# Half-width loads of x and a column-first order for the first layer's transposes, with the start-up waits rearranged

A Trainium2 kernel in raw Bass, reviewed for correctness before it was run.

## The reference

~~~python
import math
import jax, jax.numpy as jnp
from jax import lax
import numpy as np
D_MODEL = 1024
BATCH = 1
SEQ = 256
DEPTH = 2
ATTN_HEADS = 8
HEAD_DIM = 64
ATTN_WIDTH = ATTN_HEADS * HEAD_DIM
CONV_GROUPS = 8
CONV_WIDTH = D_MODEL - ATTN_WIDTH
CONV_KERNEL = 31
MIX_IN = 3 * ATTN_WIDTH + 2 * CONV_WIDTH
ROPE_THETA = 10000.0
MOBA_BLOCK = 256
MOBA_TOPK = 3
MOBA_Q_CHUNK = 32
PEER_HEADS = 8
PEER_NKEYS = 128
PEER_EXPERTS = PEER_NKEYS * PEER_NKEYS
PEER_QDIM = 256
PEER_HALF = PEER_QDIM // 2
PEER_TOPK = 16
PEER_TOK_CHUNK = 128
DEEPNORM_ALPHA = (2 * DEPTH) ** 0.25
DEEPNORM_BETA = (8 * DEPTH) ** -0.25
LN_EPS = 1e-5
kernel_name = "hymba_moba_conformer_peer_deepnorm"
def layer_norm(x, g, b):
    xf = x.astype(jnp.float32)
    mu = jnp.mean(xf, axis=-1, keepdims=True)
    xc = xf - mu
    var = jnp.mean(xc * xc, axis=-1, keepdims=True)
    y = xc * lax.rsqrt(var + LN_EPS) * g.astype(jnp.float32) + b.astype(jnp.float32)
    return y.astype(x.dtype)
def rope_tables(S):
    pos = jnp.arange(S, dtype=jnp.float32)
    inv = jnp.power(ROPE_THETA, -jnp.arange(0, HEAD_DIM, 2, dtype=jnp.float32) / HEAD_DIM)
    ang = pos[:, None] * inv[None, :]
    return jnp.cos(ang), jnp.sin(ang)
def apply_rope(t, cos, sin):
    tf = t.astype(jnp.float32)
    half = HEAD_DIM // 2
    t1, t2 = tf[..., :half], tf[..., half:]
    out = jnp.concatenate([t1 * cos - t2 * sin, t2 * cos + t1 * sin], axis=-1)
    return out.astype(t.dtype)
def split_heads(t, B, S):
    return t.reshape(B, S, ATTN_HEADS, HEAD_DIM).transpose(0, 2, 1, 3)
def moba_attention(q, k, v):
    B, H, S, Dh = q.shape
    nb = -(-S // MOBA_BLOCK)
    sp = nb * MOBA_BLOCK
    pad = ((0, 0), (0, 0), (0, sp - S), (0, 0))
    kb = jnp.pad(k, pad).reshape(B, H, nb, MOBA_BLOCK, Dh)
    vb = jnp.pad(v, pad).reshape(B, H, nb, MOBA_BLOCK, Dh)
    k_mean = jnp.mean(kb.astype(jnp.float32), axis=3)
    gate = jnp.einsum('bhsd,bhnd->bhsn', q.astype(jnp.float32), k_mean)
    q_blk = jnp.arange(S) // MOBA_BLOCK
    fully_past = jnp.arange(nb)[None, :] < q_blk[:, None]
    gate = jnp.where(fully_past, gate, -jnp.inf)
    n_sel = max(1, min(MOBA_TOPK, nb - 1))
    sel_score, sel_idx = lax.top_k(gate, n_sel)
    sel_valid = jnp.isfinite(sel_score)
    nc = S // MOBA_Q_CHUNK
    scale = HEAD_DIM ** -0.5
    b_ix = jnp.arange(B)[:, None, None, None]
    h_ix = jnp.arange(H)[None, :, None, None]
    def to_chunks(a):
        a = a.reshape(B, H, nc, MOBA_Q_CHUNK, *a.shape[3:])
        return jnp.moveaxis(a, 2, 0)
    def chunk_fn(args):
        q_c, idx_c, valid_c, start = args
        k_sel = kb[b_ix, h_ix, idx_c]
        v_sel = vb[b_ix, h_ix, idx_c]
        own = start // MOBA_BLOCK
        k_own = lax.dynamic_index_in_dim(kb, own, axis=2, keepdims=False)
        v_own = lax.dynamic_index_in_dim(vb, own, axis=2, keepdims=False)
        s_sel = jnp.einsum('bhqd,bhqrpd->bhqrp', q_c, k_sel,
                           preferred_element_type=jnp.float32) * scale
        s_sel = jnp.where(valid_c[..., None], s_sel, -jnp.inf)
        s_sel = s_sel.reshape(B, H, MOBA_Q_CHUNK, n_sel * MOBA_BLOCK)
        q_pos = start + jnp.arange(MOBA_Q_CHUNK)
        k_pos = own * MOBA_BLOCK + jnp.arange(MOBA_BLOCK)
        s_own = jnp.einsum('bhqd,bhpd->bhqp', q_c, k_own,
                           preferred_element_type=jnp.float32) * scale
        s_own = jnp.where(k_pos[None, :] <= q_pos[:, None], s_own, -jnp.inf)
        p = jax.nn.softmax(jnp.concatenate([s_sel, s_own], axis=-1), axis=-1).astype(v.dtype)
        p_sel = p[..., :n_sel * MOBA_BLOCK].reshape(B, H, MOBA_Q_CHUNK, n_sel, MOBA_BLOCK)
        p_own = p[..., n_sel * MOBA_BLOCK:]
        return (jnp.einsum('bhqrp,bhqrpd->bhqd', p_sel, v_sel)
                + jnp.einsum('bhqp,bhpd->bhqd', p_own, v_own))
    starts = jnp.arange(nc, dtype=jnp.int32) * MOBA_Q_CHUNK
    out = lax.map(chunk_fn, (to_chunks(q), to_chunks(sel_idx), to_chunks(sel_valid), starts))
    return jnp.moveaxis(out, 0, 2).reshape(B, H, S, Dh)
def conformer_conv(a, gate, w, b, g, beta):
    u = a * jax.nn.sigmoid(gate)
    u = lax.conv_general_dilated(u, w[:, None, :], window_strides=(1,),
                                 padding=[(CONV_KERNEL - 1, 0)],
                                 dimension_numbers=('NWC', 'WIO', 'NWC'),
                                 feature_group_count=CONV_WIDTH) + b
    return jax.nn.silu(layer_norm(u, g, beta))
def peer_ffn(x, w_q, sub_keys, u_tab, v_tab):
    B, S, D = x.shape
    q = (x @ w_q).reshape(B, S, PEER_HEADS, 2, PEER_HALF)
    s = jnp.einsum('bshcd,hckd->bshck', q, sub_keys, preferred_element_type=jnp.float32)
    top_s, top_i = lax.top_k(s, PEER_TOPK)
    comb = top_s[..., 0, :, None] + top_s[..., 1, None, :]
    comb = comb.reshape(B, S, PEER_HEADS, PEER_TOPK * PEER_TOPK)
    best_s, best_c = lax.top_k(comb, PEER_TOPK)
    i1 = jnp.take_along_axis(top_i[..., 0, :], best_c // PEER_TOPK, axis=-1)
    i2 = jnp.take_along_axis(top_i[..., 1, :], best_c % PEER_TOPK, axis=-1)
    expert = (i1 * PEER_NKEYS + i2).reshape(B, S, PEER_HEADS * PEER_TOPK)
    gates = jax.nn.softmax(best_s, axis=-1).reshape(B, S, PEER_HEADS * PEER_TOPK).astype(x.dtype)
    nc = S // PEER_TOK_CHUNK
    def to_chunks(a):
        a = a.reshape(B, nc, PEER_TOK_CHUNK, *a.shape[2:])
        return jnp.moveaxis(a, 1, 0)
    def chunk_fn(args):
        x_c, e_c, g_c = args
        u = u_tab[e_c]
        h = jax.nn.gelu(jnp.einsum('bcd,bced->bce', x_c, u), approximate=False)
        return jnp.einsum('bce,bced->bcd', g_c * h, v_tab[e_c])
    y = lax.map(chunk_fn, (to_chunks(x), to_chunks(expert), to_chunks(gates)))
    return jnp.moveaxis(y, 0, 1).reshape(B, S, D)
def setup_inputs(seed: int = 0) -> dict:
    key = jax.random.key(seed)
    ks = jax.random.split(key, 16)
    f32 = jnp.float32
    x = jax.random.normal(ks[0], (BATCH, SEQ, D_MODEL), f32)
    col_scale = jnp.concatenate([
        jnp.ones((2 * ATTN_WIDTH,), f32),
        jnp.full((ATTN_WIDTH,), DEEPNORM_BETA, f32),
        jnp.ones((2 * CONV_WIDTH,), f32)])
    w_in = jax.random.normal(ks[1], (DEPTH, D_MODEL, MIX_IN), f32) * D_MODEL ** -0.5 * col_scale
    conv_w = jax.random.normal(ks[2], (DEPTH, CONV_KERNEL, CONV_WIDTH), f32) * CONV_KERNEL ** -0.5
    conv_b = 0.01 * jax.random.normal(ks[3], (DEPTH, CONV_WIDTH), f32)
    conv_ln_g = 1.0 + 0.01 * jax.random.normal(ks[4], (DEPTH, CONV_WIDTH), f32)
    conv_ln_b = 0.01 * jax.random.normal(ks[5], (DEPTH, CONV_WIDTH), f32)
    w_out = jax.random.normal(ks[6], (DEPTH, D_MODEL, D_MODEL), f32) * D_MODEL ** -0.5 * DEEPNORM_BETA
    ln1_g = 1.0 + 0.01 * jax.random.normal(ks[7], (DEPTH, D_MODEL), f32)
    ln1_b = 0.01 * jax.random.normal(ks[8], (DEPTH, D_MODEL), f32)
    peer_wq = jax.random.normal(ks[9], (DEPTH, D_MODEL, PEER_HEADS * PEER_QDIM), f32) * D_MODEL ** -0.5
    peer_keys = jax.random.normal(ks[10], (DEPTH, PEER_HEADS, 2, PEER_NKEYS, PEER_HALF), f32) * PEER_HALF ** -0.5
    peer_u = jax.random.normal(ks[11], (DEPTH, PEER_EXPERTS, D_MODEL), f32) * D_MODEL ** -0.5
    peer_v = jax.random.normal(ks[12], (DEPTH, PEER_EXPERTS, D_MODEL), f32) * DEEPNORM_BETA
    ln2_g = 1.0 + 0.01 * jax.random.normal(ks[13], (DEPTH, D_MODEL), f32)
    ln2_b = 0.01 * jax.random.normal(ks[14], (DEPTH, D_MODEL), f32)
    return {"x": x, "w_in": w_in, "conv_w": conv_w, "conv_b": conv_b,
            "conv_ln_g": conv_ln_g, "conv_ln_b": conv_ln_b, "w_out": w_out,
            "ln1_g": ln1_g, "ln1_b": ln1_b, "peer_wq": peer_wq, "peer_keys": peer_keys,
            "peer_u": peer_u, "peer_v": peer_v, "ln2_g": ln2_g, "ln2_b": ln2_b}
def reference(x, w_in, conv_w, conv_b, conv_ln_g, conv_ln_b, w_out, ln1_g, ln1_b,
              peer_wq, peer_keys, peer_u, peer_v, ln2_g, ln2_b):
    B, S, _ = x.shape
    cos, sin = rope_tables(S)
    cuts = [ATTN_WIDTH, 2 * ATTN_WIDTH, 3 * ATTN_WIDTH, 3 * ATTN_WIDTH + CONV_WIDTH]
    for l in range(DEPTH):
        proj = x @ w_in[l]
        q, k, v, a, g = jnp.split(proj, cuts, axis=-1)
        q = apply_rope(split_heads(q, B, S), cos, sin)
        k = apply_rope(split_heads(k, B, S), cos, sin)
        attn = moba_attention(q, k, split_heads(v, B, S))
        attn = attn.transpose(0, 2, 1, 3).reshape(B, S, ATTN_WIDTH)
        conv = conformer_conv(a, g, conv_w[l], conv_b[l], conv_ln_g[l], conv_ln_b[l])
        mixed = jnp.concatenate([attn, conv], axis=-1) @ w_out[l]
        x = layer_norm(DEEPNORM_ALPHA * x + mixed, ln1_g[l], ln1_b[l])
        ffn = peer_ffn(x, peer_wq[l], peer_keys[l], peer_u[l], peer_v[l])
        x = layer_norm(DEEPNORM_ALPHA * x + ffn, ln2_g[l], ln2_b[l])
    return x
_drawn_inputs = setup_inputs
def setup_inputs(seed=0):
    import zlib
    import numpy as np
    out = dict(_drawn_inputs(seed))
    spreads = {}
    factors = {'conv_b': 2.841, 'conv_ln_g': 3.419, 'conv_ln_b': 3.476}
    for name, (base, spread) in spreads.items():
        noise = np.random.default_rng([zlib.crc32(name.encode()), seed]).standard_normal(out[name].shape)
        drawn = base * np.exp(spread * noise) if base else spread * noise
        out[name] = __import__('jax').numpy.asarray(drawn.astype(out[name].dtype))
    for name, factor in factors.items():
        out[name] = (out[name] * factor).astype(out[name].dtype)
    return out
~~~

## The kernel before

This version passed the check below.

Parts that the change does not touch are left out, as marked.

~~~python
from contextlib import ExitStack
import numpy as np
import concourse.bass as bass
from concourse import mybir
P = 128
SEQ, D, DEPTH = 256, 1024, 2
HEADS, DH = 8, 64
AW = HEADS * DH
CW = D - AW
TAPS = 31
PH, NK, TOPK = 8, 128, 16
HC = 2 * PH
ALPHA = (2 * DEPTH) ** 0.25
EPS = 1e-5
SCALE = DH ** -0.5
MASKED = -1e30
LOWEST = -3e38
TT = SEQ // P
KC = D // P
CT = CW // P
PAIRS = HEADS // 2
HALF = D // 2
# ... lines 23 to 28 left out
TILES = V0 + NK
RING = 4
HALF_TILES = U0 + NK - WQ0
UNITS = HALF_TILES // 2
RAW_RING, UNIT_SLOTS, UNIT_SEMS = 8, 8, 4
EARLY = 4
QP_BANKS = 3
BOUND_UNIT = 2.0 ** -26
LEAST = 2.0 ** -100
EXPONENT = 0x7F800000
LN_REACH = float(D) ** 0.5
HI_LEAD, LO_LEAD = 3, 2
WHI_LEAD, WLO_LEAD = 2, 1
GROUP = 8
GROUPS = SEQ // GROUP
GROUP_TILES = NK // 2 // GROUPS
TURN_GROUPS = RING // GROUP_TILES
TABLE_BLOCKS = 6
SHIFTS, SHIFTED = 4, 3
STRIP = P // SHIFTS
WINDOW = 288
TAP_STEPS = (2, 8, 8)
assert SHIFTS * TAP_STEPS[-1] == TAPS + 1
PE_SHARE = SHIFTS * TAP_STEPS[0]
REACH = [SHIFTS * (steps - 1) + SEQ for steps in TAP_STEPS]
assert max(REACH) + SHIFTS - 1 <= WINDOW
PER_CHUNK = TAPS + 3
TOTALS = CW // STRIP
DVE_TAPS = ((0, 0, 4, 3, 4, 4, 4, 3), (4, 6, 4, 6, 2, 0, 6, 4))
assert sum(map(sum, DVE_TAPS)) == 2 * TAPS - PE_SHARE
PROBS_RING = 4
TURNS = NK // RING
LAST = TURNS - 1
TOP_GROUPS = 4
AT_START, AT_NORM = (20, 4), (0, 44)
KEEP_X = 5
SCORE_GROUPS = HC // TOP_GROUPS
PAIR_HEADS = 2
EXP_TURN, CHOSEN_TURN = 11, 13
G_TURN = TURNS // 2
A_RESTS = ((1, 1, 1, 1), (1, 1, 1, 0)) * 4
B_RESTS = ((1, 1, 1, 1),) * 4
C_RESTS = (0, 1, 0, 1, 0, 1, 0, 1) * 2
MATCH_SUMS = 4
V_TILES = NK // 2
V_GROUPS = V_TILES // RING
V_TURN = TURNS - V_GROUPS
V_RAW_GROUPS, V_SLOTS = 3, 4
V_RAW = V_RAW_GROUPS * RING
V_AHEAD = 2
X_ADDED_AT = (5, 6)
PARTS = 2
GATE_UNIT = 2.0 ** 15
SEG = NK // 2
WIDE, NARROW = 4, 4
WIDE_SUMS = WIDE * TOPK
SUMS = WIDE_SUMS + (TOPK - WIDE) * NARROW
assert (WIDE + 1) * (NARROW + 1) > TOPK
DVE_STEPS = 431
class Signal:
    def __init__(self, ctx, nc, name, per_layer, unit=1, primed=0):
        self.sem = ctx.enter_context(nc.semaphore(name))
# ... lines 91 to 112 left out
def build(nc, x_in, stream, keys_t, conv_p, ln_p, rope, causal, x1_dram, out):
    f32, f32r, u32, bf16, f16 = (mybir.dt.float32, mybir.dt.float32r, mybir.dt.uint32,
                                 mybir.dt.bfloat16, mybir.dt.float16)
    ALU, ACT = mybir.AluOpType, mybir.ActivationFunctionType
    X = mybir.AxisListType.X
    ds = bass.ds
    ctx = ExitStack()
    with ctx:
# ... lines 121 to 245 left out
        bank = [ctx.enter_context(nc.psum_tensor(f"bank{n}", [P, 512], f32)) for n in range(8)]
# ... lines 247 to 269 left out
        squared, summed_ps = signal("unit_squared", UNITS), signal("unit_sum_ps", UNITS)
        bound_made = signal("unit_bound_made", UNITS)
        unit_made, back_made = signal("unit_made", UNITS), signal("unit_back_made", UNITS)
        sums_made = signal("bound_sums_made", 1)
        peaks_found, x_unit = signal("x_peaks_found", 2), signal("x_unit_made", 5)
        x_power = signal("x_power_made", 1)
        hi_done = signal("hi_done", TILES)
        lo_done = [signal(f"lo_done{j}", TILES // RING) for j in range(RING)]
        tile_used = signal("tile_used", TILES, primed=RING)
        x_loaded = [signal(f"x_loaded{t}", 1, 16) for t in range(TT)]
        consts_made = signal("consts_made", 1)
        pool_setup = signal("pool_setup", 1)
        x_ready = signal("x_ready", 2 * TT, primed=2 * TT)
        first_summed = signal("first_tokens_summed", 2)
        half_summed = signal("second_tokens_half_summed", 2)
        rope_in, ln1_in = signal("rope_in", 1, 16), signal("ln1_params_in", 2, 16)
        conv_in = signal("conv_params_in", 1, 16)
        keys_in = signal("keys_in", 1, 16)
        ln2_in = signal("ln2_params_in", 2, 16)
        xt_ps, xt_hi, xt_lo = signal("xt_ps", 8), signal("xt_hi", 8), signal("xt_lo", 8)
        sig_done, conv_u = signal("sigmoid_done", CT), signal("conv_u", CT)
        rotated, v_done = signal("rotated", 2 * TT), signal("v_done", TT)
        qk_ps, qk_done = signal("qk_t_ps", 4), signal("qk_t_done", 4)
        sc_ps = signal("scores_ps", HEADS)
        masks_made, eps_made = signal("masks_made", 3), signal("eps_made", 1)
        head_rows_made = signal("head_rows_made", 4)
        max_done, exp_done = signal("max_done", HEADS), signal("exp_done", 2 * HEADS)
# ... lines 297 to 325 left out
        whi_done, wlo_done = signal("w_hi_done", NK), signal("w_lo_done", NK)
        out_done = signal("out_done", 1, 16)
        act_held = ctx.enter_context(nc.semaphore("act_held"))
        pe_held = ctx.enter_context(nc.semaphore("pe_held"))
        dve_held = ctx.enter_context(nc.semaphore("dve_held"))
        pool_held = ctx.enter_context(nc.semaphore("pool_held"))
        dve_steps = ctx.enter_context(nc.semaphore("dve_steps"))
        def whole_number(column):
            return column.bitcast(mybir.dt.int32)
        def raw_of(f):
            return early_raw[:, f, :] if f < EARLY else raw_8[:, (f - EARLY) % RAW_RING, :]
        def raw_unit(q):
            first = 2 * q if 2 * q < EARLY else (2 * q - EARLY) % RAW_RING
            return (early_raw if 2 * q < EARLY else raw_8)[:, first:first + 2, :]
        def v_place(m):
            n = V0 + V_TILES + m
            return n, m // RING, n % RING
        def v_raw_of(m):
            return v_raw[:, m % V_RAW, :]
        def v_slot(g):
            return slice(g % V_SLOTS, g % V_SLOTS + 1)
        def v_accs(g):
            first = 0 if g % 2 else 4
            return [[bank[first + 2 * t + c] for c in range(2)] for t in range(TT)]
        def v_sum_bank(g):
            return bank[7 if g == 0 or g % 2 else 3][:, 0:2]
        def unit_bank(q):
            return bank[5 if q == 0 else 2 if q == 1 else 3][:, SEQ + q % 2:SEQ + q % 2 + 1]
# ... lines 354 to 356 left out
            before = 0 if 2 * q < EARLY else (q - EARLY // 2) // UNIT_SEMS
            return unit_loads(q)(layer, 2 * (before + 1))
        block = ctx.enter_context(nc.Block())
        @block.sync
        def _(sp):
            def load(turn, rows, j):
                sp.wait_ge(*lo_done[j](0, turn))
                sp.dma_start(raw[:, j, :], stream[ds((RING * rows + j) * P, P), :])\
                  .then_inc(*raw_in[j].one)
            sp.dma_start(raw[:, 0, :], stream[0:P, :]).then_inc(*raw_in[0].one)
            for t in range(TT):
                sp.dma_start(x[:, t, :], x_in[t * P:(t + 1) * P, :]).then_inc(*x_loaded[t].one)
            for j in range(1, RING):
                sp.dma_start(raw[:, j, :], stream[j * P:(j + 1) * P, :]).then_inc(*raw_in[j].one)
            turns = TILES // RING
            attn, conv = WO0 // RING, WO0 // RING + 1
            for layer in range(DEPTH):
                first = layer * turns
                if layer:
                    sp.wait_ge(*tile_used(layer - 1, TILES))
                sp.dma_start(conv_sb[:, :, :], conv_p[ds(layer * P, P), :]).then_inc(*conv_in.one)
                for s in range(SHIFTS):
                    column = (CT - SHIFTED) * PER_CHUNK + s
                    sp.dma_start(four_taps[s * STRIP:(s + 1) * STRIP, :, :],
                                 conv_p[ds(layer * P, P),
                                        column:column + SHIFTED * PER_CHUNK - SHIFTS]
                                 .rearrange("(b c) n -> c b n", c=STRIP))\
                      .then_inc(*four_taps_in.one)
                sp.dma_start(rope_sb[:, :, :, :], rope).then_inc(*rope_in.one)
                with sp.Fori(first + 1, first + attn) as turn:
                    for j in range(RING):
                        load(turn, turn, j)
# ... lines 389 to 391 left out
                for f in range(HALF_TILES):
                    n = WQ0 + f
                    if f == 0:
                        sp.wait_ge(*normed(layer, CT))
                        sp.wait_ge(*qk_ps(layer, 4))
                    elif EARLY <= f < EARLY + RING:
                        before = n - 2 * RING
                        sp.wait_ge(*lo_done[before % RING](layer, before // RING + 1))
                    elif EARLY + RING <= f < EARLY + RAW_RING:
                        sp.wait_ge(*tile_used(layer, n - 3 * RING + 1))
                    elif f >= EARLY + RAW_RING:
                        before = n - RAW_RING
                        sp.wait_ge(*lo_done[before % RING](layer, before // RING + 1))
                    sp.dma_start(raw_of(f), stream[ds((layer * TILES + n) * P, P), :])\
                      .then_inc(*unit_loads(f // 2).one)
                def load_v(m):
                    n = V0 + V_TILES + m
                    if m < V_RAW:
                        sp.wait_ge(*wlo_done(layer, 8 + RING * (m + 1)))
                    else:
                        sp.wait_ge(*lo_done[n % RING](layer, (n - V_RAW) // RING + 1))
                    sp.dma_start(v_raw_of(m), stream[ds((layer * TILES + n) * P, P), :])\
                      .then_inc(*v_in[m // 2 % (V_RAW // 2)].one)
# ... lines 415 to 425 left out
                if layer + 1 < DEPTH:
                    for j in range(RING):
                        before = V0 + V_TILES - RING + j
                        sp.wait_ge(*lo_done[j](layer, before // RING + 1))
                        sp.dma_start(raw[:, j, :], stream[ds(((layer + 1) * TILES + j) * P, P), :])\
                          .then_inc(*raw_in[j].one)
            for t in range(TT):
                for c in range(2):
                    cols = slice(c * HALF, (c + 1) * HALF)
                    sp.wait_ge(*x_ready(DEPTH - 1, 2 * t + c + 1))
                    sp.dma_start(out[t * P:(t + 1) * P, cols], x[:, t, cols])\
                      .then_inc(*out_done.one)
            sp.wait_ge(*out_done(0, 2 * TT))
        @block.gpsimd
        def _(pool):
# ... lines 441 to 443 left out
            nc.gpsimd.memset(tri_f[:, :], 0.0)
            nc.gpsimd.memset(ident[:, :], 0.0).then_inc(*pool_setup.one)
            pool.wait_ge(*pool_setup(0, 1))
            nc.gpsimd.affine_select(out=tri_f[:, :], in_=tri_f[:, :], compare_op=ALU.is_ge,
# ... lines 448 to 462 left out
            for layer in range(DEPTH):
# ... lines 464 to 531 left out
                for i in range(V_TURN - V_AHEAD, TURNS):
                    for j in range(RING):
                        if i < V_TURN:
                            w_rest(i, j)
                        else:
                            half_w_rest(RING * i + j)
                        g = i - (V_TURN - V_AHEAD) - 1
                        if j == 0 and 0 <= g < V_GROUPS:
                            v_scale(g)
        @block.scalar
        def _(act):
            act.wait_ge(*consts_made(0, 1))
            for _ in range(RING):
                act.sem_inc(gelu_done.sem, 1)
            for layer in range(DEPTH):
                def head(turn, j, following=False):
                    turn, j = turn + j // RING, j % RING
                    after = 0
                    if following:
                        after = (HALF_TILES + V_TILES) // RING
                    elif turn >= WQ0 // RING:
# ... lines 553 to 556 left out
                def slot_of(f):
                    return slice(f // 2 % UNIT_SLOTS, f // 2 % UNIT_SLOTS + 1)
                def half_head(f):
                    n = WQ0 + f
# ... lines 561 to 568 left out
                    nc.scalar.activation(unread[:, :, :], raw_unit(q), ACT.Square,
                                         accum_out=squares[:, q % 2:q % 2 + 1])\
                      .then_inc(*squared.one)
                def next_head(f):
                    if f < HALF_TILES:
                        half_head(f)
                    else:
                        head(0, WQ0 + f)
                def x_head(layer, done, t, c):
                    act.wait_ge(*xt_ps(layer, done + 2 * t + c + 1))
                    src = ring_banks[2 * t + c][:, :].rearrange("p (k t) -> p k t", k=4)
                    here = slice(4 * c, 4 * c + 4), 0, slice(t * P, (t + 1) * P)
                    if done:
                        act.wait_ge(*x_unit(layer, 4))
                        nc.scalar.activation(xt_half[:, here[0], here[1], here[2]], src, ACT.Copy,
                                             scale=x_peak[:, 5:6]).then_inc(*xt_hi.one)
                    else:
                        nc.scalar.activation(xt[:, here[0], here[1], here[2]], src, ACT.Copy)\
                          .then_inc(*xt_hi.one)
                def root(which, t):
                    act.wait_ge(*ln_meaned(layer, TT * which + t + 1))
                    nc.scalar.activation(ln_spare[:, :], res[:, t, :], ACT.Square,
                                         bias=ln_mean[:, t:t + 1],
                                         accum_out=ln_squares[:, t:t + 1])\
                      .then_inc(*ln_squared.one)
                    act.wait_ge(*ln_squared(layer, TT * which + t + 1))
                    nc.scalar.activation(ln_std[:, t:t + 1], ln_squares[:, t:t + 1], ACT.Sqrt,
                                         scale=1.0 / D, bias=eps[:, :]).then_inc(*ln_root.one)
                if layer == 0:
                    act.wait_ge(*eps_made(0, 1))
                if layer == 0:
                    head(0, AG0)
                    x_head(0, 0, 0, 0)
                x_head(layer, 0, 0, 1)
                x_head(layer, 0, 1, 0)
                x_head(layer, 0, 1, 1)
                for n in range(AG0 + (2 if layer else 1), AG0 + HI_LEAD):
                    head(0, n)
                def qk_transposed(c):
                    act.wait_ge(*qk_ps(layer, c + 1))
                    pairs = slice(2 * (c % 2), 2 * (c % 2) + 2)
                    src = acc_banks[c][:, :].rearrange("p (k t) -> p k t", k=2)
                    if c < 2:
                        act.wait_ge(*head_rows_made(0, 4))
# ... lines 613 to 879 left out
                for i in range(V_TURN, TURNS):
                    for j in range(RING):
                        v_window(i, j)
                nc.scalar.preload_act_table(ACT.Sqrt)
                root(1, 0)
                if layer + 1 < DEPTH:
                    head(0, TILES + AG0, True)
                    head(0, TILES + AG0 + 1, True)
                    x_head(layer + 1, 0, 0, 0)
                root(1, 1)
        @block.vector
        def _(dve):
            vec = nc.vector
            dve.wait_ge(*consts_made(0, 1))
            for n, half in enumerate((0, 0, 1, 0, 1)):
                vec.tensor_copy(key_block[:, n], iota[:, half * SEG:(half + 1) * SEG])\
                   .then_inc(*blocks_made.one)
            dve.wait_ge(*blocks_made(0, 5))
            for _ in range(2):
                dve.sem_inc(w_done.sem, 1)
            vec.memset(eps[:, :], EPS).then_inc(*eps_made.one)
            vec.memset(sums_of[:, :], BOUND_UNIT).then_inc(*sums_made.one)
            for e in range(2):
                for row in range(2):
                    vec.memset(head_rows[DH * row:DH * (row + 1), e:e + 1], float(e == row))\
                       .then_inc(*head_rows_made.one)
            vec.tensor_copy(ident_b[:, :], ident[:, :]).then_inc(*masks_made.one)
            vec.tensor_copy(ident_h[:, :], ident[:, :]).then_inc(*masks_made.one)
            vec.tensor_copy(tri[:, :], tri_f[:, :]).then_inc(*masks_made.one)
            for layer in range(DEPTH):
                step = Steps(dve, dve_steps, layer * DVE_STEPS, DVE_STEPS)
                def rest(turn, j):
                    turn, j = turn + j // RING, j % RING
                    dve.wait_ge(*hi_done(layer, RING * turn + (j + 1)))
                    vec.tensor_tensor(lo[:, j, :], raw[:, j, :], hi[:, j, :].bitcast(f32),
                                      ALU.subtract).then_inc(*lo_done[j].one)
                def bound_of(q):
                    dve.wait_ge(*summed_ps(layer, q + 1))
                    src = unit_bank(q)
                    slot = slice(q, q + 1)
                    vec.tensor_scalar(bound[:, slot].bitcast(u32), src.bitcast(u32), 1, EXPONENT,
                                      ALU.logical_shift_right, ALU.bitwise_and)\
                       .then_inc(*bound_made.one)
                def half_rest(f):
# ... lines 924 to 926 left out
                    vec.scalar_tensor_tensor(here[:, 1, :], raw_of(f), to_half[:, slot:slot + 1],
                                             here[:, 0, :], ALU.mult, ALU.subtract)\
                       .then_inc(*lo_done[n % RING].one)
                    if f % 2 == 0 and 2 <= f // 2 + 1 < UNITS:
                        bound_of(f // 2 + 1)
                    if f // 2 + 2 == UNITS and f % 2:
                        dve.wait_ge(*bound_made(layer, UNITS))
                        vec.tensor_reduce(w_unit[:, 2:3], bound[:, HC // 2:UNITS], X, ALU.max)\
# ... lines 935 to 950 left out
                def v_sums_out(g, t):
                    done = 2 * TT * (g + 1)
                    if t == 0:
                        dve.wait_ge(*tile_used(layer, V0 + V_TILES + RING * (g + 1)))
                        if g < 0:
                            dve.wait_ge(*wlo_done(layer, SEG))
                        else:
                            dve.wait_ge(*v_back_made(layer, g + 1))
                            dve.wait_ge(*v_out(layer, done))
                        for n, after in enumerate(X_ADDED_AT):
                            if g == after:
                                dve.wait_ge(*x_added(layer, n + 1))
                    for c in range(2):
                        here, src = v_sum[:, t, c * HALF:(c + 1) * HALF], v_accs(g)[t][c][:, :]
                        if g < 0:
                            vec.tensor_copy(here, src).then_inc(*v_out.one)
# ... lines 967 to 970 left out
                    dve.wait_ge(*x1_back(layer, TT))
                    dve.wait_ge(*v_out(layer, before))
                    vec.scalar_tensor_tensor(v_sum[:, t, :], x[:, t, :], ALPHA, v_sum[:, t, :],
                                             ALU.mult, ALU.add).then_inc(*x_added.one)
                def any_rest(n):
                    if WQ0 <= n < V0:
                        half_rest(n - WQ0)
                    else:
                        rest(0, n)
                def x_rests(done):
                    for t, c in ((0, 0), (0, 1), (1, 0), (1, 1)):
                        dve.wait_ge(*xt_hi(layer, done + 2 * t + c + 1))
                        src = ring_banks[2 * t + c][:, :].rearrange("p (k t) -> p k t", k=4)
                        if done:
                            here = xt_half[:, 4 * c:4 * c + 4, :, t * P:(t + 1) * P]
                            vec.scalar_tensor_tensor(here[:, :, 1, :], src, x_peak[:, 5:6],
                                                     here[:, :, 0, :], ALU.mult, ALU.subtract)\
                               .then_inc(*xt_lo.one)
                        else:
                            here = xt[:, 4 * c:4 * c + 4, :, t * P:(t + 1) * P]
                            vec.tensor_tensor(here[:, :, 1, :], src, here[:, :, 0, :].bitcast(f32),
                                              ALU.subtract).then_inc(*xt_lo.one)
                def layer_norm(which, gain, shift, last):
                    halves = [slice(c * HALF, (c + 1) * HALF) for c in range(2)]
                    def summed(t, c):
                        cols, sums = halves[c], acc_banks[2 * t + c][:, :]
                        if which:
                            step(vec.scalar_tensor_tensor(
                                res[:, t, cols], sums, v_back[:, v_slot(V_GROUPS - 1)],
                                v_sum[:, t, cols], ALU.mult, ALU.add,
                                accum_out=ln_sum[:, 2 * t + c:2 * t + c + 1]))
                        else:
                            step(vec.scalar_tensor_tensor(
                                res[:, t, cols], x[:, t, cols], ALPHA, sums, ALU.mult, ALU.add,
                                accum_out=ln_sum[:, 2 * t + c:2 * t + c + 1]))
                    def centred_gain(t):
# ... lines 1007 to 1010 left out
                        dve.wait_ge(*ln_meaned(layer, TT * which + t + 1))
                        for cols in halves:
                            step(vec.scalar_tensor_tensor(
                                x[:, t, cols], res[:, t, cols], ln_mean[:, t:t + 1],
                                gain[:, cols], ALU.add, ALU.mult))
                    def scaled_shift(t):
                        dve.wait_ge(*ln_root(layer, TT * which + t + 1))
                        step(vec.reciprocal(ln_rstd[:, t:t + 1], ln_std[:, t:t + 1]))
                        step.settle()
                        for cols in halves:
                            vec.scalar_tensor_tensor(
                                x[:, t, cols], x[:, t, cols], ln_rstd[:, t:t + 1],
                                shift[:, cols], ALU.mult, ALU.add).then_inc(*last.one)
                    dve.wait_ge(*first_summed(layer, which + 1))
                    summed(0, 0)
                    summed(0, 1)
                    centred_gain(0)
                    dve.wait_ge(*half_summed(layer, which + 1))
                    summed(1, 0)
                    scaled_shift(0)
                    dve.wait_ge(*tile_used(layer, (WQ0, TILES)[which]))
                    summed(1, 1)
                    centred_gain(1)
                    scaled_shift(1)
                if layer == 0:
                    rest(0, AG0)
                    x_rests(0)
                    for t in range(TT):
                        dve.wait_ge(*x_loaded[t](0, 1))
                        dve.sem_inc(*x_ready.one)
                        dve.sem_inc(*x_ready.one)
                else:
                    x_rests(0)
                    rest(0, AG0)
                rest(0, AG0 + 1)
                step(vec.memset(u_pad[:, :, 0:TAPS - 1], 0.0))
                step(vec.memset(u_pad[:, :, TAPS - 1 + SEQ:WINDOW], 0.0))
                tap, tap_step, tapped = [0, PE_SHARE], [0, 0], [0]
                def taps(count, chunks):
                    for _ in range(count):
                        left = [(TAPS - tap[c], c) for c in range(chunks) if tap[c] < TAPS]
                        other = [pair for pair in left if pair[1] != tapped[0]]
                        c = max(other or left)[1]
                        n = tap[c]
                        window, weight = u_pad[:, c, n:n + SEQ], conv_sb[:, c, n:n + 1]
# ... lines 1056 to 1458 left out
                for g in range(V_GROUPS):
                    for j in range(RING):
# ... lines 1461 to 1463 left out
                        if j < TT:
                            v_sums_out(g - 1, j)
                        if j == 2 and g + V_AHEAD < V_GROUPS:
                            v_bound_of(g + V_AHEAD)
                        if j == 3 and g in X_ADDED_AT:
                            add_x(X_ADDED_AT.index(g), 2 * TT * (g + 1))
                dve.wait_ge(*x_added(layer, TT))
                dve.wait_ge(*v_out(layer, 2 * TT * V_GROUPS))
                dve.wait_ge(*v_back_made(layer, V_GROUPS))
                dve.wait_ge(*ln2_in(layer, 2))
                layer_norm(1, ln2_g, ln2_b, x_ready)
                assert step.n == DVE_STEPS, step.n
        @block.tensor
        def _(pe):
            mm = nc.tensor.matmul
            for _ in range(RING):
                pe.sem_inc(tile_used.sem, 1)
            pe.wait_ge(*consts_made(0, 1))
            pe.wait_ge(*masks_made(0, 3))
            pe.wait_ge(*sums_made(0, 1))
            for layer in range(DEPTH):
                def keep_clock(count):
                    for n in range(count):
                        c, k = n % 2, n // 2 % 4
                        mm(ring_banks[2 + c][:, k * P:(k + 1) * P], ident_b[:, :], tri[:, :],
                           start=True, stop=True)
                def transpose_x(ready, t, c):
                    pe.wait_ge(*ready)
                    for k in range(4):
                        cols = slice((4 * c + k) * P, (4 * c + k + 1) * P)
                        last = nc.tensor.transpose(ring_banks[2 * t + c][:, k * P:(k + 1) * P],
                                                   x[:, t, cols], ident[:, :])
                    last.then_inc(*xt_ps.one)
                def weight(part, slot, k):
                    return (hi, lo)[part][:, slot, k * P:(k + 1) * P]
# ... lines 1499 to 1510 left out
                        mm(dst, weight(0, slot, k), xt[:, k, 1, :], start=False, stop=False)
                        last = mm(dst, weight(1, slot, k), xt[:, k, 0, :], start=False,
                                  stop=k == KC - 1)
                    last.then_inc(*tile_used.one)
                def half_tile(slot, dst):
                    tile_by_x(slot, dst, half_weight, xt_half)
                def first_by_x(n0, dsts, done, ready, clock_products, weight=weight, xt=xt,
                               between=None):
                    tiles = list(enumerate(dsts, n0))
                    for t in range(TT):
                        keep_clock(clock_products[t])
                        for c in range(2):
                            transpose_x(ready(t, c), t, c)
                        if between and t == 0:
                            between()
                    for c in range(2):
                        pe.wait_ge(*xt_hi(layer, done + 2 + c + 1))
                        for n, dst in tiles:
                            if c == 0:
                                pe.wait_ge(*hi_done(layer, n + 1))
                            for k in range(4 * c, 4 * c + 4):
                                mm(dst, weight(0, n % RING, k), xt[:, k, 0, :], start=k == 0,
                                   stop=False)
                    for c in range(2):
                        pe.wait_ge(*xt_lo(layer, done + 2 + c + 1))
                        for n, dst in tiles:
                            for k in range(4 * c, 4 * c + 4):
                                mm(dst, weight(0, n % RING, k), xt[:, k, 1, :], start=False,
                                   stop=False)
                    for n, dst in tiles:
                        pe.wait_ge(*lo_done[n % RING](layer, n // RING + 1))
                        for k in range(KC):
                            last = mm(dst, weight(1, n % RING, k), xt[:, k, 0, :], start=False,
                                      stop=k == KC - 1)
                        last.then_inc(*tile_used.one)
                def tokens_by_tile(t, slot, stationary, chunks, banks, first, final):
                    for n, (k, col, c) in enumerate(chunks):
                        dst, cols = banks[c][:, :], slice(col, col + HALF)
                        begin = first and n < len(banks)
                        end = final and n >= len(chunks) - len(banks)
                        mm(dst, stationary(0, t, k), hi[:, slot, cols], start=begin, stop=False)
                        mm(dst, stationary(0, t, k), lo[:, slot, cols], start=False, stop=False)
                        last = mm(dst, stationary(1, t, k), hi[:, slot, cols], start=False,
                                  stop=end)
                    return last
# ... lines 1556 to 1559 left out
                def half_tokens(t, slot, columns, banks, first, final):
                    tok = slice(t * P, (t + 1) * P)
                    for c in columns:
                        dst, cols = banks[c][:, :], slice(c * HALF, (c + 1) * HALF)
                        mm(dst, w_half[:, slot, 0, tok], half_w[:, slot, 0, cols], start=first,
                           stop=False)
                        mm(dst, w_half[:, slot, 0, tok], half_w[:, slot, 1, cols], start=False,
                           stop=False)
                        last = mm(dst, w_half[:, slot, 1, tok], half_w[:, slot, 0, cols],
                                  start=False, stop=final)
                    return last
                def last_tiles(wait, stationary=None):
                    halves = [(0, 0, 0), (0, HALF, 1)]
                    def piece_of(t, j, chunks):
                        if stationary is None:
# ... lines 1575 to 1587 left out
                                last.then_inc(*tile_used.one)
                            elif j == RING - 1:
                                last.then_inc(*half_summed.one)
                def x_part(part, t, k):
                    return xt[:, k, part, t * P:(t + 1) * P]
                def mixed_part(part, t, k):
                    return mixed[:, k, part, t * P:(t + 1) * P]
                model_banks = [[acc_banks[2 * t], acc_banks[2 * t + 1]] for t in range(TT)]
                def x_of_last(t, c):
                    return x_ready(layer, 2 * t + c + 1 - 2 * TT) if layer else x_loaded[t](0, 1)
                def qk_transposed(c):
                    src = (q_sb, k_sb)[c // 2]
                    pe.wait_ge(*rotated(layer, 2 if c < 2 else 4))
                    for k in range(2):
                        pair = 2 * (c % 2) + k
                        for t in range(TT):
                            last = nc.tensor.transpose(
                                acc_banks[c][:, k * SEQ + t * P:k * SEQ + (t + 1) * P],
                                src[:, t, pair * P:(pair + 1) * P], ident[:, :])
                    last.then_inc(*qk_ps.one)
                early = 2 if layer else 1
                first_by_x(AG0, [ag_banks[0][e][:, 0:SEQ] for e in range(early)], 0, x_of_last,
                           AT_NORM if layer else AT_START)
                for n in range(AG0 + early, QKV0):
                    pe.wait_ge(*lo_done[n % RING](layer, n // RING + 1))
                    tile_by_x(n % RING, ag_banks[(n - AG0) // 2][(n - AG0) % 2][:, 0:SEQ])
                def conv_chunk(n):
                    pe.wait_ge(*spread_made(layer, n + 1))
                    pe.wait_ge(*shifted_in[n](layer, SHIFTS))
                    dst = conv_banks[CT - SHIFTED + n]
                    for k in range(TAP_STEPS[n]):
                        for b in range(SHIFTS):
                            last = mm(dst[b * STRIP:(b + 1) * STRIP, 0:SEQ], spread[n][:, b, k, :],
# ... lines 1621 to 1623 left out
                def qkv_half(n, t):
# ... lines 1625 to 1627 left out
                    last = tokens_by_tile(t, n % RING, x_part,
                                          [(2 * m, 0, 0), (2 * m + 1, HALF, 0)],
                                          [bank[2 * g + t]], m == 0, m == 3)
                    if t == TT - 1:
# ... lines 1632 to 1635 left out
                def sums_of_chunks(which, src):
                    cols = slice(which * SEQ, (which + 1) * SEQ)
                    for c in range(CT):
                        last = mm(sums_bank[c * STRIP:(c + 1) * STRIP, cols], ones[:, 0:STRIP],
                                  src[:, c, :], start=True, stop=True)
                    last.then_inc(*sums_ps.one)
                def total_of_chunks(which, done):
                    pe.wait_ge(*sums_out(layer, which + 1))
                    mm(total_bank[:, which * SEQ:(which + 1) * SEQ], ones[:, :],
                       chunk_sums[:, which, :], start=True, stop=True).then_inc(*done.one)
                for m in range(KC):
                    if m % 4 == 0:
# ... lines 1648 to 1873 left out
def kernel(x, w_in, conv_w, conv_b, conv_ln_g, conv_ln_b, w_out, ln1_g, ln1_b,
# ... lines 1875 to 1878 left out
    L = DEPTH
# ... lines 1880 to 1897 left out
    args = [nc.dram_tensor(f"in_{name}", a.shape, mybir.dt.float32, kind="ExternalInput").ap()
            for name, a in arrays.items()]
    result = nc.dram_tensor("result", (SEQ, D), mybir.dt.float32, kind="ExternalOutput").ap()
    x1_dram = nc.dram_tensor("x1_kept", (SEQ, D), mybir.dt.float32, kind="Internal").ap()
# ... lines 1902 to 1905 left out
~~~

## The change

The change shortens the start of the first layer. x is loaded in four half-width pieces, the left halves of both token tiles first. The transposes, their high and low splits and the waits follow that order through `place_of_x`, so the transposes and splits of the left halves can begin before the right halves arrive. The sigmoid table is preloaded, and the tensor engine waits only for the two mask copies that its warm-up products read; the remaining setup waits move behind the first tile.

~~~diff
--- before.py
+++ after.py
@@ -275,9 +275,9 @@
         x_power = signal("x_power_made", 1)
         hi_done = signal("hi_done", TILES)
         lo_done = [signal(f"lo_done{j}", TILES // RING) for j in range(RING)]
         tile_used = signal("tile_used", TILES, primed=RING)
-        x_loaded = [signal(f"x_loaded{t}", 1, 16) for t in range(TT)]
+        x_loaded = [[signal(f"x_loaded{t}{c}", 1, 16) for c in range(2)] for t in range(TT)]
         consts_made = signal("consts_made", 1)
         pool_setup = signal("pool_setup", 1)
         x_ready = signal("x_ready", 2 * TT, primed=2 * TT)
         first_summed = signal("first_tokens_summed", 2)
@@ -331,8 +331,10 @@
         pool_held = ctx.enter_context(nc.semaphore("pool_held"))
         dve_steps = ctx.enter_context(nc.semaphore("dve_steps"))
         def whole_number(column):
             return column.bitcast(mybir.dt.int32)
+        def place_of_x(layer, done, t, c):
+            return done + (2 * t + c if layer or done else 2 * c + t) + 1
         def raw_of(f):
             return early_raw[:, f, :] if f < EARLY else raw_8[:, (f - EARLY) % RAW_RING, :]
         def raw_unit(q):
             first = 2 * q if 2 * q < EARLY else (2 * q - EARLY) % RAW_RING
@@ -362,11 +364,16 @@
             def load(turn, rows, j):
                 sp.wait_ge(*lo_done[j](0, turn))
                 sp.dma_start(raw[:, j, :], stream[ds((RING * rows + j) * P, P), :])\
                   .then_inc(*raw_in[j].one)
+            def load_x(c):
+                cols = slice(c * HALF, (c + 1) * HALF)
+                for t in range(TT):
+                    sp.dma_start(x[:, t, cols], x_in[t * P:(t + 1) * P, cols])\
+                      .then_inc(*x_loaded[t][c].one)
+            load_x(0)
             sp.dma_start(raw[:, 0, :], stream[0:P, :]).then_inc(*raw_in[0].one)
-            for t in range(TT):
-                sp.dma_start(x[:, t, :], x_in[t * P:(t + 1) * P, :]).then_inc(*x_loaded[t].one)
+            load_x(1)
             for j in range(1, RING):
                 sp.dma_start(raw[:, j, :], stream[j * P:(j + 1) * P, :]).then_inc(*raw_in[j].one)
             turns = TILES // RING
             attn, conv = WO0 // RING, WO0 // RING + 1
@@ -539,8 +546,9 @@
                         if j == 0 and 0 <= g < V_GROUPS:
                             v_scale(g)
         @block.scalar
         def _(act):
+            nc.scalar.preload_act_table(ACT.Sigmoid)
             act.wait_ge(*consts_made(0, 1))
             for _ in range(RING):
                 act.sem_inc(gelu_done.sem, 1)
             for layer in range(DEPTH):
@@ -574,9 +582,9 @@
                         half_head(f)
                     else:
                         head(0, WQ0 + f)
                 def x_head(layer, done, t, c):
-                    act.wait_ge(*xt_ps(layer, done + 2 * t + c + 1))
+                    act.wait_ge(*xt_ps(layer, place_of_x(layer, done, t, c)))
                     src = ring_banks[2 * t + c][:, :].rearrange("p (k t) -> p k t", k=4)
                     here = slice(4 * c, 4 * c + 4), 0, slice(t * P, (t + 1) * P)
                     if done:
                         act.wait_ge(*x_unit(layer, 4))
@@ -596,12 +604,15 @@
                                          scale=1.0 / D, bias=eps[:, :]).then_inc(*ln_root.one)
                 if layer == 0:
                     act.wait_ge(*eps_made(0, 1))
                 if layer == 0:
+                    x_head(0, 0, 0, 0)
+                    x_head(0, 0, 1, 0)
                     head(0, AG0)
-                    x_head(0, 0, 0, 0)
-                x_head(layer, 0, 0, 1)
-                x_head(layer, 0, 1, 0)
+                    x_head(0, 0, 0, 1)
+                else:
+                    x_head(layer, 0, 0, 1)
+                    x_head(layer, 0, 1, 0)
                 x_head(layer, 0, 1, 1)
                 for n in range(AG0 + (2 if layer else 1), AG0 + HI_LEAD):
                     head(0, n)
                 def qk_transposed(c):
@@ -890,8 +901,10 @@
         @block.vector
         def _(dve):
             vec = nc.vector
             dve.wait_ge(*consts_made(0, 1))
+            vec.tensor_copy(ident_b[:, :], ident[:, :]).then_inc(*masks_made.one)
+            vec.tensor_copy(tri[:, :], tri_f[:, :]).then_inc(*masks_made.one)
             for n, half in enumerate((0, 0, 1, 0, 1)):
                 vec.tensor_copy(key_block[:, n], iota[:, half * SEG:(half + 1) * SEG])\
                    .then_inc(*blocks_made.one)
             dve.wait_ge(*blocks_made(0, 5))
@@ -902,11 +915,9 @@
             for e in range(2):
                 for row in range(2):
                     vec.memset(head_rows[DH * row:DH * (row + 1), e:e + 1], float(e == row))\
                        .then_inc(*head_rows_made.one)
-            vec.tensor_copy(ident_b[:, :], ident[:, :]).then_inc(*masks_made.one)
             vec.tensor_copy(ident_h[:, :], ident[:, :]).then_inc(*masks_made.one)
-            vec.tensor_copy(tri[:, :], tri_f[:, :]).then_inc(*masks_made.one)
             for layer in range(DEPTH):
                 step = Steps(dve, dve_steps, layer * DVE_STEPS, DVE_STEPS)
                 def rest(turn, j):
                     turn, j = turn + j // RING, j % RING
@@ -976,11 +987,11 @@
                     if WQ0 <= n < V0:
                         half_rest(n - WQ0)
                     else:
                         rest(0, n)
-                def x_rests(done):
-                    for t, c in ((0, 0), (0, 1), (1, 0), (1, 1)):
-                        dve.wait_ge(*xt_hi(layer, done + 2 * t + c + 1))
+                def x_rests(done, parts=((0, 0), (0, 1), (1, 0), (1, 1))):
+                    for t, c in parts:
+                        dve.wait_ge(*xt_hi(layer, place_of_x(layer, done, t, c)))
                         src = ring_banks[2 * t + c][:, :].rearrange("p (k t) -> p k t", k=4)
                         if done:
                             here = xt_half[:, 4 * c:4 * c + 4, :, t * P:(t + 1) * P]
                             vec.scalar_tensor_tensor(here[:, :, 1, :], src, x_peak[:, 5:6],
@@ -1032,14 +1043,15 @@
                     summed(1, 1)
                     centred_gain(1)
                     scaled_shift(1)
                 if layer == 0:
+                    x_rests(0, ((0, 0), (1, 0)))
                     rest(0, AG0)
-                    x_rests(0)
+                    x_rests(0, ((0, 1), (1, 1)))
                     for t in range(TT):
-                        dve.wait_ge(*x_loaded[t](0, 1))
-                        dve.sem_inc(*x_ready.one)
-                        dve.sem_inc(*x_ready.one)
+                        for c in range(2):
+                            dve.wait_ge(*x_loaded[t][c](0, 1))
+                            dve.sem_inc(*x_ready.one)
                 else:
                     x_rests(0)
                     rest(0, AG0)
                 rest(0, AG0 + 1)
@@ -1478,10 +1490,9 @@
             mm = nc.tensor.matmul
             for _ in range(RING):
                 pe.sem_inc(tile_used.sem, 1)
             pe.wait_ge(*consts_made(0, 1))
-            pe.wait_ge(*masks_made(0, 3))
-            pe.wait_ge(*sums_made(0, 1))
+            pe.wait_ge(*masks_made(0, 2))
             for layer in range(DEPTH):
                 def keep_clock(count):
                     for n in range(count):
                         c, k = n % 2, n // 2 % 4
@@ -1516,24 +1527,26 @@
                     tile_by_x(slot, dst, half_weight, xt_half)
                 def first_by_x(n0, dsts, done, ready, clock_products, weight=weight, xt=xt,
                                between=None):
                     tiles = list(enumerate(dsts, n0))
-                    for t in range(TT):
-                        keep_clock(clock_products[t])
-                        for c in range(2):
-                            transpose_x(ready(t, c), t, c)
-                        if between and t == 0:
+                    by_place = sorted((place_of_x(layer, done, t, c), t, c)
+                                      for t in range(TT) for c in range(2))
+                    for place, t, c in by_place:
+                        if place % 2:
+                            keep_clock(clock_products[(place - done) // 2])
+                        transpose_x(ready(t, c), t, c)
+                        if between and place - done == 2:
                             between()
                     for c in range(2):
-                        pe.wait_ge(*xt_hi(layer, done + 2 + c + 1))
+                        pe.wait_ge(*xt_hi(layer, place_of_x(layer, done, TT - 1, c)))
                         for n, dst in tiles:
                             if c == 0:
                                 pe.wait_ge(*hi_done(layer, n + 1))
                             for k in range(4 * c, 4 * c + 4):
                                 mm(dst, weight(0, n % RING, k), xt[:, k, 0, :], start=k == 0,
                                    stop=False)
                     for c in range(2):
-                        pe.wait_ge(*xt_lo(layer, done + 2 + c + 1))
+                        pe.wait_ge(*xt_lo(layer, place_of_x(layer, done, TT - 1, c)))
                         for n, dst in tiles:
                             for k in range(4 * c, 4 * c + 4):
                                 mm(dst, weight(0, n % RING, k), xt[:, k, 1, :], start=False,
                                    stop=False)
@@ -1593,9 +1606,9 @@
                 def mixed_part(part, t, k):
                     return mixed[:, k, part, t * P:(t + 1) * P]
                 model_banks = [[acc_banks[2 * t], acc_banks[2 * t + 1]] for t in range(TT)]
                 def x_of_last(t, c):
-                    return x_ready(layer, 2 * t + c + 1 - 2 * TT) if layer else x_loaded[t](0, 1)
+                    return x_ready(layer, 2 * t + c + 1 - 2 * TT) if layer else x_loaded[t][c](0, 1)
                 def qk_transposed(c):
                     src = (q_sb, k_sb)[c // 2]
                     pe.wait_ge(*rotated(layer, 2 if c < 2 else 4))
                     for k in range(2):
@@ -1607,8 +1620,11 @@
                     last.then_inc(*qk_ps.one)
                 early = 2 if layer else 1
                 first_by_x(AG0, [ag_banks[0][e][:, 0:SEQ] for e in range(early)], 0, x_of_last,
                            AT_NORM if layer else AT_START)
+                if layer == 0:
+                    pe.wait_ge(*masks_made(0, 3))
+                    pe.wait_ge(*sums_made(0, 1))
                 for n in range(AG0 + early, QKV0):
                     pe.wait_ge(*lo_done[n % RING](layer, n // RING + 1))
                     tile_by_x(n % RING, ag_banks[(n - AG0) // 2][(n - AG0) % 2][:, 0:SEQ])
                 def conv_chunk(n):
~~~

## The check

The check is the build for the chip, then a run in the instruction-level simulator with its race detector on. The run must end, and the outputs must be finite and agree with the reference within bounds. The ways it can end:

A. it passes
B. a data race: two accesses to the same memory (SBUF, PSUM or DRAM) that nothing orders, a PSUM bank conflict among them
C. a semaphore race: a wait that different increments can meet, or an increment or clear that is not ordered with a wait and can change what the wait sees
D. deadlock or hang: instructions wait on each other for ever, whether the build finds the cycle, the simulator stops, or the run times out
E. NaN or inf turns up in an output or on the way
F. wrong values: finite, but they differ from the reference by more than the check allows
G. a read of memory that was never written or still holds another tile's data, or an access out of bounds
H. the build refuses the kernel: no space, an operand or instruction that the hardware rules do not allow, or a check of the builder such as low-precision accumulation
I. the chip stops the program with an error

## The review, before the run

**Load split.** `load_x(c)` fills `x[:, t, cols]` and increments `x_loaded[t][c]`. Each piece has its own semaphore and one DMA of 16. `transpose_x` for `(t, c)` reads only columns `(4 * c + k) * P`, which is the piece it waited for. The vector engine waits for each of the four before raising `x_ready` once, four times in all, the same total as before. Safe.

**Counts under the new order.** For layer 0 with `done == 0`, `place_of_x` gives (0,0)=1, (1,0)=2, (0,1)=3, (1,1)=4.
- The tensor engine increments `xt_ps` in sorted place order.
- The scalar engine runs `x_head` as (0,0), (1,0), `head`, (0,1), (1,1), so `xt_hi` rises in that order.
- The vector engine's two `x_rests` calls raise `xt_lo` in the same order.
- The products wait for the place of `(TT - 1, c)`, which is 2 and then 4, so both token tiles of that half are ready.
- In layer 1, or with `done` at 4, the function returns the old `done + 2 * t + c + 1`. The waits become 3 and 4 above `done`, as before.

**Deadlock.** `rest(0, AG0)` needs `hi_done` 1. The scalar engine raises it after two `x_head` calls, which need only `xt_ps` 1 and 2. No cycle.

**Masks.** `ident_b` and `tri` are now the first two increments of `masks_made`, both from the vector engine in program order. `masks_made(0, 2)` covers what `keep_clock` reads. `ident_h` and `sums_of` get their waits after `first_by_x`. Safe.

**Warm-up products among the transposes.** This place deserves the least trust. `keep_clock` writes `ring_banks[2 + c][:, k * P:(k + 1) * P]`, which are banks 2 and 3 of the ring. `transpose_x` writes `ring_banks[2 * t + c]`.

In the old order, the second batch ran after the `t == 0` transposes (banks 0 and 1) and before those of `t == 1` (banks 2 and 3). It therefore landed in banks that held nothing yet.

The new loop calls `keep_clock(clock_products[(place - done) // 2])` at places 1 and 3. In layer 0 the tensor engine now does the following:
1. Place 1: 20 products into ring banks 2 and 3, then the transpose (0,0) into bank 0.
2. Place 2: the transpose (1,0) into bank 2, raising `xt_ps` to 2.
3. Place 3: `AT_START[1]` = 4 products, before the transpose (0,1).

Those four go to bank 2 columns 0:128, bank 3 columns 0:128, bank 2 columns 128:256 and bank 3 columns 128:256. Bank 2 already holds the transposed second-token left half.

Its readers are `x_head(0, 0, 1, 0)`, released by `xt_ps` at 2, and the low split for (1,0), released by `xt_hi` at 2. `keep_clock` has no wait. The wait inside `transpose_x(ready(t, c), t, c)` comes after the products and concerns a DMA, not these readers. Nothing orders the four tensor-engine writes against the scalar and vector reads of the same bytes.

The PSUM page of the Trainium skill says the hardware does not arbitrate when TensorE writes a bank × quadrant that another engine reads. The products use `start=True`, so they also replace chunks 0 and 1 of x transposed for tokens 128–255 with `tri`. The scalar engine still has (0,0) to copy first, so it would probably read the replaced data. The values would then be wrong too, but the race detector should object at this pair of accesses first.

Layer 1 keeps the row-first order, so its batch of 44 still precedes both `t == 1` transposes. With `done` at 4 the order is also unchanged.

**Rest.** `place % 2` works because `done` is even where shown. `between` fires after the second transpose, as before. The sigmoid preload only moves a table load. Two more semaphores are a small increase.

Chances: A 4, B 87, C 1, D 1, E 2, F 4, G 0, H 1, I 0.

Forecast: B

## The result

The version failed with a data race.

~~~text
PsumBankConflict: PSUM bank conflict (core 0): Activation READ(bank6) and the earlier PE WRITE(bank6) both use PSUM bank 6, partitions 0-31, and nothing orders them: the earlier instruction is PE instruction #31 and engine Activation is only synchronized with PE instructions through #28. Two engines may not access one 2048-byte PSUM bank within the same 32-partition quadrant at the same time, reads included and whether or not their bytes overlap (here partitions 0-127 on PE and 0-127 on Activation): the bank is one single-ported RAM per partition and the hardware does not arbitrate. On trn2 the NEFF runs to completion and NRT reports TRAINIUM_NC_ERROR_TYPE_PSUM_COLLISION (NRT_EXEC_COMPLETED_WITH_ERR, code 1004), a colliding read can return corrupted data and a colliding Activation or DVE write is mostly dropped; measured for every pairing of a PE write, an Activation read or write and a DVE read or write in one block, clean across quadrants and across banks. Order the two with a semaphore wait, or put them on different banks. (neuron-cc's scheduler fences such pairs, in a pass concourse does not run; Tile serializes the accesses to each PSUM bank.)
Prior Instruction I-10095 :  PE Matmult out=[dt.float32@bank6_set+128:[[512, 128], [1, 128]]] in=[dt.bfloat16@causal_83_set:[[128, 128], [1, 128]], dt.bfloat16@ident_b_82_set:[[128, 128], [1, 128]]] start_tensor_calc=True stop_tensor_calc=True tile_size=(128, 128) tile_position=(0, 0) 
Current Instruction I-2326 : ACT Activation wait:S[xt_ps]>=2 out=[dt.float32r@xt_75_set+128:[[4096, 128], [512, 4], [1, 128]]] in=[dt.float32@bank6_set:[[512, 128], [1, 512]], 0, 1, 0] func=ActivationFunctionType.Copy  update:S[xt_hi]++1
~~~

## The repair

A later version passed the same check. Against the failing version:

~~~diff
--- before.py
+++ after.py
@@ -1487,22 +1487,23 @@
                 assert step.n == DVE_STEPS, step.n
         @block.tensor
         def _(pe):
             mm = nc.tensor.matmul
             for _ in range(RING):
                 pe.sem_inc(tile_used.sem, 1)
             pe.wait_ge(*consts_made(0, 1))
             pe.wait_ge(*masks_made(0, 2))
             for layer in range(DEPTH):
-                def keep_clock(count):
+                def keep_clock(count, clock_after_norm):
                     for n in range(count):
                         c, k = n % 2, n // 2 % 4
-                        mm(ring_banks[2 + c][:, k * P:(k + 1) * P], ident_b[:, :], tri[:, :],
+                        spare = (ring_banks if clock_after_norm else acc_banks)[2 + c]
+                        mm(spare[:, k * P:(k + 1) * P], ident_b[:, :], tri[:, :],
                            start=True, stop=True)
                 def transpose_x(ready, t, c):
                     pe.wait_ge(*ready)
                     for k in range(4):
                         cols = slice((4 * c + k) * P, (4 * c + k + 1) * P)
                         last = nc.tensor.transpose(ring_banks[2 * t + c][:, k * P:(k + 1) * P],
                                                    x[:, t, cols], ident[:, :])
                     last.then_inc(*xt_ps.one)
                 def weight(part, slot, k):
@@ -1526,19 +1527,19 @@
                 def half_tile(slot, dst):
                     tile_by_x(slot, dst, half_weight, xt_half)
                 def first_by_x(n0, dsts, done, ready, clock_products, weight=weight, xt=xt,
                                between=None):
                     tiles = list(enumerate(dsts, n0))
                     by_place = sorted((place_of_x(layer, done, t, c), t, c)
                                       for t in range(TT) for c in range(2))
                     for place, t, c in by_place:
                         if place % 2:
-                            keep_clock(clock_products[(place - done) // 2])
+                            keep_clock(clock_products[(place - done) // 2], layer or done)
                         transpose_x(ready(t, c), t, c)
                         if between and place - done == 2:
                             between()
                     for c in range(2):
                         pe.wait_ge(*xt_hi(layer, place_of_x(layer, done, TT - 1, c)))
                         for n, dst in tiles:
                             if c == 0:
                                 pe.wait_ge(*hi_done(layer, n + 1))
                             for k in range(4 * c, 4 * c + 4):
~~~

## Why

The lines at fault are the new loop in `first_by_x`:

`if place % 2:`
`    keep_clock(clock_products[(place - done) // 2])`
`transpose_x(ready(t, c), t, c)`

`keep_clock` still wrote `ring_banks[2 + c][:, k * P:(k + 1) * P]`, with no wait of its own. Those ring banks are also where `transpose_x` puts the second token tile, at `ring_banks[2 * t + c]` with `t == 1`.

In the earlier order the second batch ran after both `t == 0` transposes and before both `t == 1` transposes. Ring banks 2 and 3 then held nothing that anyone still had to read. For layer 0 the change made the order (0,0), (1,0), (0,1), (1,1). Place 2 now fills ring bank 2, and the second batch follows at place 3.

The tool's numbers fit this order. Count one PE instruction for each matmul and each transpose, starting from 1 and skipping waits and semaphore increments:
- #1 to #20: the 20 products of `AT_START[0]`.
- #21 to #24: the four transposes of (0,0).
- #25 to #28: the four transposes of (1,0). The last raises `xt_ps` to 2.
- #29 to #32: the four products of `AT_START[1]`.

In the second batch, `n == 2` gives `c == 0` and `k == 1`, so #31 writes columns 128 to 255 of ring bank 2. The message names PE #31 with output `bank6_set+128` and 128 columns, and says that Activation is synchronized only through #28. The counting rule is inferred, but both numbers and the column offset agree with it. Bank 6 is therefore `ring_banks[2]`.

The Activation instruction waits for `xt_ps` at 2 and reads all 512 columns of bank 6 into `xt` at offset 128. That is `x_head(0, 0, 1, 0)`. A wait for 2 covers #28 and nothing after it, so #29 and #31 are unordered with the read. The wait inside `transpose_x` at place 3 comes after the products and concerns the load of x, so it does not help.

The conflict is more than two accesses to one bank. #29 and #31 use `start=True` and replace chunks 0 and 1 of the transposed x for tokens 128 to 255. The low split for (1,0) on the vector engine reads the same bank and is exposed in the same way. The printed message reports only the Activation pair, and no run shows the resulting values.

In the repair, this line removes the fault:

`spare = (ring_banks if clock_after_norm else acc_banks)[2 + c]`

The call passes `layer or done`, the same condition by which `place_of_x` chooses the row-first order. Where the column-first order holds, the products go to `acc_banks[2]` and `acc_banks[3]`. Elsewhere they stay in the ring banks, where the second batch still precedes the `t == 1` transposes. The new parameter and the changed call only carry that choice.

This cures the fault, because the writes no longer touch a bank that has a reader waiting. The definition of `acc_banks` is left out above. That these banks are free at the start of layer 0 rests on the passing run. The repair leaves the load split, mask order, table preload and moved waits as the failing version had them.

The evidence does not settle why the tool named #31 and not #29, which by the same count also writes bank 6.

## On a chip

It would do harm on a chip: the Trainium skill's "PSUM — Partial Sum Buffer" page says that a TensorE write meeting a ScalarE read in one bank and quadrant raises the collision error and mostly returns wrong data to the reader. By the code, products that land before the copy without overlapping it would still leave mask values in place of part of x. The extent depends on timing, and no chip run is shown.

## The review in hindsight

The review was right in both the letter and the place. The deciding step was to write out the tensor engine's order for layer 0 and set the destination banks of `keep_clock` beside those of `transpose_x`. It saw that "Bank 2 already holds the transposed second-token left half" when the four products run. It then saw that the wait directly after the products "concerns a DMA, not these readers". The tool's pair, a PE product into bank 6 against the Activation that waits for `xt_ps` at 2, is the pair it named.

One sentence is loose. It says that nothing orders "the four tensor-engine writes against the scalar and vector reads of the same bytes". By the review's own list only two of the four go to ring bank 2. The other two go to ring bank 3, whose transpose is not issued until place 4, so they overwrite nothing that is waiting to be read. This does not alter the conclusion.

## What to carry to other kernels

When a change reorders the producers of several buffers, list again every filler or warm-up write that borrowed one of those buffers while it was idle. Such a write may have no wait because the old order alone made it safe. Compare the semaphore value that releases each reader with the engine's full instruction order, since a wait covers the producer that raised it and nothing issued afterwards. If the borrowed buffer now holds live data, or its PSUM bank has a reader that nothing orders with the filler, move the filler elsewhere, and check there too that the bank's earlier and later users are ordered with it.
